# A change to a kernel

A Trainium2 kernel in Tile. Each change is traced through the code before it is run; then its result is given, and at the end why.

## The inputs

From the reference program:

~~~python
D_MODEL = 1024
BATCH = 1
SEQ = 1024
DEPTH = 1
DEC_BATCH = 8
DEC_SEQ = 8
PAST_LEN = 8192
PAGE_SIZE = 128
SGU_WIDTH = D_MODEL
SGU_GROUPS = 4
SGU_CHUNK = 128
MLSTM_WIDTH = D_MODEL
MLSTM_HEADS = 4
MLSTM_DK = MLSTM_WIDTH // MLSTM_HEADS
MLSTM_DV = MLSTM_WIDTH // MLSTM_HEADS
MLSTM_CHUNK = 128
POOL_WIDTH = D_MODEL
POOL_WINDOWS = (2, 4, 8, 16)
POOL_GROUPS = 4
POOL_BUF = 15
N_BRANCH = 3
EPS = 1e-6
IN_SIZES = (N_BRANCH * D_MODEL, SGU_WIDTH, SGU_WIDTH, SGU_WIDTH,
            MLSTM_WIDTH, MLSTM_WIDTH, MLSTM_WIDTH, MLSTM_WIDTH, MLSTM_WIDTH,
            MLSTM_HEADS, MLSTM_HEADS, POOL_WIDTH, POOL_WIDTH)
N_IN = sum(IN_SIZES)
kernel_name = "gated_sgu_mlstm_pool_decoder_step"
_first_inputs = setup_inputs
_narrow_inputs = setup_inputs
~~~

The reference program's inputs, by name, type and shape:

~~~text
x_prompt: float32 [1, 1024, 1024]
x_sample: float32 [8, 8, 1024]
c_prompt: float32 [1, 1024]
c_sample: float32 [8, 1024]
state_mlstm_C: float32 [1, 8, 4, 256, 256]
state_mlstm_n: float32 [1, 8, 4, 256]
state_mlstm_m: float32 [1, 8, 4]
state_pool: float32 [1, 8, 15, 1024]
w_mod: float32 [1, 1024, 3072]
b_mod: float32 [1, 3072]
norm_g: float32 [1, 1024]
w_in: float32 [1, 1024, 13320]
b_if: float32 [1, 8]
sgu_ln_g: float32 [1, 1024]
sgu_ln_b: float32 [1, 1024]
w_sgu: float32 [1, 4, 128, 128]
b_sgu: float32 [1, 4, 128]
mlstm_norm_g: float32 [1, 1024]
w_pool: float32 [1, 4, 256, 256]
pool_scale: float32 [1, 1024]
w_br_a: float32 [1, 1024, 1024]
w_br_b: float32 [1, 1024, 1024]
w_br_c: float32 [1, 1024, 1024]
w_out: float32 [1, 1024, 1024]
final_norm_g: float32 [1024]
~~~

## The kernel

This version passes the check below. Parts that the changes do not touch are left out, as marked.

~~~python
import numpy as np
import concourse.bacc as bacc
import concourse.bass as bass
import concourse.tile as tile
from concourse import mybir
from concourse.bass_utils import run_bass_kernel_spmd
F32 = mybir.dt.float32
F32R = mybir.dt.float32r
AF = mybir.ActivationFunctionType
ALU = mybir.AluOpType
PSUM = bass.MemoryType.PSUM
DRAM = bass.MemoryType.DRAM
D = 1024
TP = 1024
NB = 8
TS = 64
T = TP + TS
NH = 4
KT = 8
EPS = 1e-6
# ... lines 21 to 27 left out
PW = 264
HT = 272
MG7 = 5
PACE = 1.5
class Stream:
# ... lines 33 to 41 left out
        self.live = 0
# ... lines 43 to 46 left out
    def add(self, src, cols=256, seven=False):
# ... lines 48 to 55 left out
    def raw(self, name):
        self.live += 1
        return self.kb.wraw.tile([128, 528], F32, tag="raw", name=self.kb.nm(name))
    def load(self):
        if self.nload >= len(self.loads):
            return
        p, q = self.loads[self.nload]
        t = p["raw"][q] = self.raw("raw")
        if p["seven"]:
            kh, f = ((0, 0), (0, 1), (1, 1), (1, 0))[q]
            self.kb.nc.sync.dma_start(t[:, :512], p["src"][kh, f])
        else:
            c = p["cols"]
            self.kb.nc.sync.dma_start(t[:, : 2 * c].rearrange("p (k c) -> p k c", c=c), p["src"][:, q * 2 : q * 2 + 2, :])
        self.nload += 1
    def fetch(self, want):
        while self.nload < min(want, len(self.loads)):
            if self.live >= self.RAW - 1 and self.nload >= self.steps[self.nprep][2]:
                p, j, _ = self.steps[self.nprep]
# ... lines 75 to 77 left out
    def flush(self):
        if self.pending is not None:
            lo, src, hi = self.pending
            self.pending = None
            self.kb.V.tensor_tensor(out=lo, in0=src, in1=hi.bitcast(F32), op=ALU.subtract)
    def step(self):
# ... lines 84 to 89 left out
        raw = p["raw"]
        n = 512 if p["seven"] else 2 * p["cols"]
        V = kb.V
# ... lines 93 to 110 left out
        hi, lo = (kb.wsp.tile([128, 528], F32R, tag="u", name=kb.nm(x))[:, :n] for x in ("whi", "wlo"))
# ... lines 112 to 124 left out
        if self.pending is not None and any(self.pending[0] is u[1] for u in p["u"][:n]):
# ... lines 126 to 132 left out
class Builder:
# ... lines 134 to 138 left out
        self.V = tc.nc.vector
        self.A = tc.nc.scalar
        self.G = tc.nc.gpsimd
        self.PE = tc.nc.tensor
        self.S = tc.nc.sync
# ... lines 144 to 149 left out
    def nm(self, s):
        self.uid += 1
        return f"{s}_{self.uid}"
    def slot(self, shape, dt=F32, name="s"):
        n = int(np.prod(shape[1:]))
        assert n <= SW, shape
        t = self.slots.tile([128, SW], dt, tag="s", name=self.nm(name))
        v = t[: shape[0], :n]
        if len(shape) == 3:
            v = v.rearrange("p (a b) -> p a b", b=shape[2])
        elif len(shape) == 4:
            v = v.rearrange("p (a b c) -> p a b c", b=shape[2], c=shape[3])
        return v
    def ps(self):
        return self.psum.tile([128, 512], F32, tag="ps", name=self.nm("ps"))
    def const(self, shape, name, dt=F32):
        return self.consts.tile(shape, dt, name=name)
    def cload(self, key, shape=None, src=None):
        src = self.i[key] if src is None else src
        t = self.const(list(shape or src.shape), "c_" + key)
        self.S.dma_start(t, src)
        return t
    def split(self, src, hi, lo):
        self.A.copy(hi, src)
        self.V.tensor_tensor(out=lo, in0=src, in1=hi.bitcast(F32), op=ALU.subtract)
# ... lines 175 to 181 left out
        self.V.scalar_tensor_tensor(out=t, in0=y, scalar=-0.5, in1=x, op0=ALU.mult, op1=ALU.mult)
        self.V.tensor_tensor(out=t, in0=t, in1=y, op=ALU.mult)
        self.V.scalar_tensor_tensor(out=y, in0=t, scalar=1.5, in1=y, op0=ALU.add, op1=ALU.mult)
# ... lines 185 to 202 left out
    def prep_some(self, panel, u, total):
        self.st.flush()
        want = -(-NQ * (u + 2) // max(1, total - 1))
        nxt = self.st.queue.index(panel) + 1
# ... lines 207 to 246 left out
    def a_panel(self, panel, acts, stack, evac, cols=256, order=range(9)):
# ... lines 248 to 250 left out
        for u, t in enumerate(order):
            p = self.ps()
            if t < 8:
                ts = slice(t * 128, t * 128 + 128)
                for k in range(KT):
                    ah, al = acts[k]
                    for j, (a, w) in enumerate(((ah, 0), (ah, 1), (al, 0))):
                        self.PE.matmul(p[:, :cols], a[:, ts], part(panel, w, k, cs),
                                       start=(k == 0 and j == 0), stop=(k == KT - 1 and j == 2))
# ... lines 260 to 262 left out
            else:
                for k in range(KT):
                    for j in range(2):
                        self.PE.matmul(p[:, :cols], stack[:, k, :], part(panel, j, k, cs),
                                       start=(k == 0 and j == 0), stop=(k == KT - 1 and j == 1))
                r = self.tmp.tile([64, PW], F32, tag="smp", name=self.nm("smp"), bufs=2)
                self.A.copy(r[:, :cols], p[64:128, :cols])
# ... lines 270 to 275 left out
    def seven(self, panel, B, evac, scale=None):
        V, A, PE, st = self.V, self.A, self.PE, self.st
        bank = {}
        for x, ns in (("p", (1, 2)), ("y", (5, 3)), ("x", (6,)), ("z", (7, 4))):
            t = self.pairs.tile([128, 2, 512], F32, tag=x, name=self.nm(x))
# ... lines 281 to 283 left out
        def temp(name):
            return self.tmp.tile([128, 2 * HT], F32, tag="tt", name=self.nm(name), bufs=5).rearrange("p (g n) -> p g n", g=2)
# ... lines 286 to 290 left out
        for i, n in enumerate(self.ORDER):
            st.need(panel, i + 1)
            wh, wl = panel["u"][i]
            for g in range(2):
                gs = slice(g * HT, g * HT + HT)
                for j in range(4):
                    bh, bl = B[n][j]
                    ks = slice(j * 128, j * 128 + 128)
                    for m, (w, b) in enumerate(((wh, bh), (wh, bl), (wl, bh))):
                        PE.matmul(bank[n][:, g, :HT], w[:, ks], b[:, gs], start=(n in (1, 5, 6, 7) and j == 0 and m == 0),
                                  stop=(j == 3 and m == 2), skip_group_check=True)
            st.units -= 1
            if n == 1:
                u = temp("u")
                if scale is None:
                    A.copy(u, cut(1))
# ... lines 307 to 324 left out
            for _ in range(2):
# ... lines 326 to 331 left out
    def build(self):
        tc = self.tc
        with (
            tc.tile_pool(name="consts", bufs=1) as self.consts,
            tc.tile_pool(name="wraw", bufs=Stream.RAW) as self.wraw,
            tc.tile_pool(name="wsp", bufs=2 * Stream.UNITS) as self.wsp,
            tc.tile_pool(name="tmp", bufs=3) as self.tmp,
            tc.tile_pool(name="slots", bufs=34) as self.slots,
            tc.tile_pool(name="dram", bufs=1, space=DRAM) as self.dram,
# ... lines 341 to 345 left out
    def body(self):
        i = self.i
        self.st = st = Stream(self)
# ... lines 349 to 368 left out
        self.vd = self.dtile([T, D], "vd")
        self.od = self.dtile([T, D], "od")
        self.zd = [self.dtile([128, T], f"zd{f}") for f in range(8)]
        self.uzd = self.dtile([8, 128, T], "uzd")
        self.vad = self.dtile([T, D], "vad")
# ... lines 374 to 380 left out
        self.gated = self.dtile([9, D], "gated")
        tc = self.tc
        with tc.tile_pool(name="psumA", bufs=8, space=PSUM) as self.psum:
            self.start()
        with tc.tile_pool(name="pairs", bufs=1, space=PSUM) as self.pairs:
            self.seven_panels()
        with tc.tile_pool(name="psumB", bufs=8, space=PSUM) as self.psum:
            self.inputs_of_mixers()
            self.merge_gates()
            self.finish()
    def start(self):
        i, V, A, G, PE, S = self.i, self.V, self.A, self.G, self.PE, self.S
        smp = slice(TP, T)
        bview = lambda ap: ap.rearrange("p (b j) -> p b j", j=8)
        bcol = lambda ap: ap.unsqueeze(2).to_broadcast([128, 8, 8])
        cnt = {}
# ... lines 397 to 403 stand in the diff
            n = nxt("ml")
            raws[n] = [self.slot([128, 4, 256], name="ss") for _ in range(2)]
            for j in range(2):
                S.dma_start(raws[n][j], i["w_mod"][panels[n]][:, 4 * j : 4 * j + 4, :])
        def x_load():
            k = nxt("xl")
            xs[k] = self.slot([128, T], name="x")
            S.dma_start(xs[k], i["xT"][k])
        cT = self.const([128, KT, 9], "cT")
        S.dma_start(cT, i["cT"])
        bmod = self.cload("bmodT")
        ng = self.cload("norm_gT")
        zero = self.zero = self.const([128, 64], "zero")
        G.memset(zero, 0.0)
        def keep_warm(n=4):
            p = self.ps()
            for _ in range(n):
                PE.matmul(p[:64, :64], zero, zero, start=True, stop=True)
        keep_warm(20)
        self.mhalf = self.const([128, 16], "mhalf")
# ... lines 424 to 434 stand in the diff
        rs = self.const([128, 9], "rs")
# ... lines 436 to 450 stand in the diff
                if n < 4:
                    V.tensor_scalar(am[:, k, :], v, bmod[:, 1, k : k + 1], ng[:, k : k + 1], ALU.add, ALU.mult)
                else:
# ... lines 454 to 470 stand in the diff
            hi = self.slot([128, T], F32R, name="xhi")
            A.activation(hi[:, :TP], x[:, :TP], AF.Copy, scale=am[:, k, 0:1])
            V.tensor_tensor(out=bview(x[:, smp]), in0=bview(x[:, smp]), in1=bcol(am[:, k, 1:9]), op=ALU.mult)
            A.copy(hi[:, smp], x[:, smp])
            xsp[k] = [hi, None]
        def x_low():
            k = nxt("xlo")
            x = xs[k]
            hi = xsp[k][0]
            lo = xsp[k][1] = self.slot([128, T], F32R, name="xlo")
            V.scalar_tensor_tensor(out=lo[:, :TP], in0=x[:, :TP], scalar=am[:, k, 0:1], in1=hi[:, :TP].bitcast(F32),
                                   op0=ALU.mult, op1=ALU.subtract)
            V.tensor_tensor(out=lo[:, smp], in0=x[:, smp], in1=hi[:, smp].bitcast(F32), op=ALU.subtract)
        def mms(part):
            n = nxt(part)
            w, k = (w0, w1)[n // KT], n % KT
            if part == "high" and k == 0:
                sums.append([self.ps() for _ in range(6)])
            ah, al = xsp[k]
            for u in range(6):
                f, (g0, m) = u // 3, GROUPS[u % 3]
                fs = slice(f * 128, f * 128 + 128)
                for j, (ww, a) in enumerate(((1, al),) if part == "low" else ((1, ah), (0, ah))):
                    PE.matmul(sums[-1][u][:, :m], self.st.part(w, 1 - ww, k, fs), a[:, g0 : g0 + m],
                              start=(k == 0 and part == "high" and j == 0), stop=(k == KT - 1 and part == "low"))
# ... lines 496 to 502 stand in the diff
            V.tensor_scalar(ms[:, :8], p[:, :8], 1.0 / D, EPS, ALU.mult, ALU.add)
            V.tensor_scalar(ms[:64, 8:9], p[:64, 8:9], 1.0 / D, EPS, ALU.mult, ALU.add)
            self.rsqrt(rs, ms, rt)
            rb.append(self.slot([128, T], name="rb"))
        def rms_rows():
            b = nxt("rr")
            t0, t1 = ((0, 4), (4, 9))[b]
            ps = [self.ps() for _ in range(-(-(t1 - t0) // 4))]
            for t in range(t0, t1):
                m = 128 if t < 8 else 64
                o = (t - t0) % 4 * 128
                PE.matmul(ps[(t - t0) // 4][:, o : o + m], rs[:m, t : t + 1].to_broadcast([m, 128]), self.ident[:m, :m],
                          start=True, stop=True)
            for q, p in enumerate(ps):
                o = (t0 + 4 * q) * 128
                n = min(t1 * 128, o + 512, T) - o
                A.copy(rb[0][:, o : o + n], p[:, :n])
        def h_scale():
            k = nxt("hs")
            x = xs[k]
            V.scalar_tensor_tensor(out=x[:, :TP], in0=x[:, :TP], scalar=am[:, k, 0:1], in1=rb[0][:, :TP], op0=ALU.mult,
                                   op1=ALU.mult)
            V.tensor_tensor(out=x[:, smp], in0=x[:, smp], in1=rb[0][:, smp], op=ALU.mult)
            V.tensor_tensor(out=bview(x[:, smp]), in0=bview(x[:, smp]), in1=bcol(sm[:, k, 1:9]), op=ALU.add)
        def h_make():
            k = nxt("hm")
            x = xs[k]
# ... lines 530 to 532 left out
            self.split(x, hh, hl)
            self.h.append((hh, hl))
# ... lines 535 to 537 left out
        def shift_split():
            self.scs2 = self.slot([128, KT, 64], F32R, name="scs2")
            V.tensor_copy(self.scs2, zero.unsqueeze(1).to_broadcast([128, KT, 64]))
            A.copy(self.scs2[:, :, 0:9], sm)
            V.tensor_tensor(out=self.scs2[:, :, 32:41], in0=sm, in1=self.scs2[:, :, 0:9].bitcast(F32), op=ALU.subtract)
        def shift_mm():
            w = (w0, w1)[nxt("sh")]
            p = self.ps()
            for k in range(KT):
                for j in range(2):
                    PE.matmul(p[:64, :256], self.scs2[:, k, :], self.st.part(w, j, k, slice(0, 256)),
                              start=(k == 0 and j == 0), stop=(k == KT - 1 and j == 1))
            t = self.tmp.tile([64, PW], F32, tag="smp", name=self.nm("smp"), bufs=2)
            A.copy(t[:, :256], p[:64, :256])
            turned.append(t)
            self.st.units -= 4
        def shift_turn():
            t = turned.pop(0)
            p = self.ps()
            for j in range(2):
                PE.matmul(p[:, j * 16 : j * 16 + 9], t[:, j * 128 : j * 128 + 128], self.sel, start=True, stop=True)
            r = self.tmp.tile([128, 2, 9], F32, tag="sw", name=self.nm("sw"), bufs=2)
            V.tensor_copy(r, p[:, 0:32].rearrange("p (f x) -> p f x", x=16)[:, :, 0:9])
            sw.append(r)
        def raw_rows():
            r = [self.slot([128, T], name="row") for _ in range(2)]
            for u in range(6):
# ... lines 565 to 570 left out
                else:
                    A.copy(d, sums[-1][u][:, :n])
            rows.append(r)
        def finish_rows(n):
            shift_turn()
            yield
            for f in range(2):
                r = rows[n][f]
                if n == 0:
                    V.tensor_tensor(out=r, in0=r, in1=rb[0], op=ALU.mult)
                A.activation(r[:, :TP], r[:, :TP], AF.Identity, bias=sw[n][:, f, 0:1])
                V.tensor_tensor(out=bview(r[:, smp]), in0=bview(r[:, smp]), in1=bcol(sw[n][:, f, 1:9]), op=ALU.add)
                G.dma_start(self.qd[2 * n + f], r)
                yield
            rows[n] = None
            if n == 0:
# ... lines 587 to 601 stand in the diff
        self.B = {n: [None] * 4 for n in range(1, 8)}
        self.t2 = {}
        self.t4 = {}
        self.side = [finish_rows(0), finish_rows(1)] + [self.gen_factors(j) for j in range(4)]
        self.pace = 2
        self.b_panel(self.pan["q", 2], self.h, self.evac_rows(2, self.qd))
        while len(self.side) > 2:
            self.advance(self.side)
# ... lines 610 to 616 left out
        self.xs = None
        self.pace = 1
    def gen_factors(self, j):
        V, A = self.V, self.A
        W = 2 * HT
        a, b = self.xs.pop(j), self.xs.pop(j + 4)
        a0, a1, b0, b1 = a[:, :W], a[:, W:], b[:, :W], b[:, W:]
        V.tensor_tensor(out=a0, in0=a1, in1=a0, op=ALU.subtract)
        V.tensor_tensor(out=a1, in0=b1, in1=a1, op=ALU.subtract)
        yield
        V.tensor_tensor(out=b1, in0=b1, in1=a0, op=ALU.subtract)
        V.tensor_tensor(out=b0, in0=b0, in1=b1, op=ALU.subtract)
        yield
        t13 = [self.slot([128, T], F32R, name="t13") for _ in range(2)]
        self.split(a, *t13)
        yield
        if j % 2 == 0:
            self.t2[j // 2] = [self.slot([128, T], F32R, name="t2") for _ in range(2)]
        half = slice((j % 2) * W, (j % 2) * W + W)
        t2 = [t[:, half] for t in self.t2[j // 2]]
        self.split(b1, *t2)
        self.t4[j] = b0
        lo, up = slice(0, W), slice(W, T)
        both = lambda t, s: tuple(x[:, s] for x in t)
        self.B[1][j] = both(self.h[j], lo)
        self.B[2][j] = both(self.h[j + 4], lo)
        self.B[3][j] = both(self.h[j + 4], up)
        self.B[4][j] = both(self.h[j], up)
        self.B[5][j] = both(t13, lo)
# ... lines 646 to 648 left out
    def put_t4(self, j):
        self.split(self.t4.pop(j), *self.B[4][j])
    def seven_panels(self):
        V, A, G, S = self.V, self.A, self.G, self.S
        W = 2 * HT
        view = lambda t: t.rearrange("p (g n) -> p g n", g=2)
        for nm_, n in self.SEVEN:
            if nm_ != "za":
                rows = {}
            def row(f, t, rows=rows):
                if f not in rows:
                    rows[f] = [self.slot([128, T], name="row"), 0]
# ... lines 661 to 665 left out
            def evac(f, t, src, nm_=nm_):
                d = row(f, t)
                if nm_ == "k":
                    if (f, t) == (0, 0):
                        A.mul(d, src, 0.0625)
                    else:
                        A.copy(d, src)
# ... lines 673 to 678 left out
                else:
                    x = self.tmp.tile([128, W], F32, tag="tt", name=self.nm("ev"), bufs=5)
# ... lines 681 to 690 left out
        self.hs = self.slot([128, KT, 128], F32R, name="hstack")
        for k in (4, 5, 6, 7, 0, 1, 2, 3):
            hh, hl = self.h[k]
            A.copy(self.hs[:, k, 0:64], hh[:, TP:T].bitcast(F32))
            G.tensor_copy(self.hs[:, k, 64:128], hl[:, TP:T].bitcast(F32))
        self.B = None
    def evac_rows(self, n, dst):
        st = {}
        def evac(f, g, ps):
            g0, w = GROUPS[g]
            if f not in st:
                st[f] = [self.slot([128, T], name="row"), 0]
            self.A.copy(st[f][0][:, g0 : g0 + w], ps)
            st[f][1] += 1
            if st[f][1] == 3:
                self.G.dma_start(dst[2 * n + f], st.pop(f)[0])
        return evac
# ... lines 708 to 741 stand in the diff
        i, V, A, G, S = self.i, self.V, self.A, self.G, self.S
        self.w_sguT = self.slot([128, NH, 128], name="sgc")
        self.bsgu = self.slot([128, 8, 128], name="bsgu")
        S.dma_start(self.w_sguT, i["w_sguT"])
        self.w_sguS = self.cload("w_sguS")
        cm = self.slot([128, 128], name="keep")
        S.dma_start(cm, i["keep"])
        cms = self.slot([64, 64], name="keepS")
        S.dma_start(cms, i["keepS"])
        for j in range(2):
# ... lines 752 to 758 stand in the diff
        self.n0 = self.cload("state_nT")
        self.ngc = self.cload("mnorm_gT")
        self.psc = self.cload("pool_scaleT")
        self.invc = self.const([128, NH, 16], "invc")
        S.dma_start(self.invc, i["invcnt"].partition_broadcast(128))
        for g in range(NH):
            V.tensor_tensor(out=self.w_sguT[:, g, :], in0=self.w_sguT[:, g, :], in1=cm, op=ALU.mult)
            V.tensor_tensor(out=self.w_sguS[:, g, :], in0=self.w_sguS[:, g, :], in1=cms, op=ALU.mult)
# ... lines 767 to 772 left out
        self.gsb = self.const([128, 9, 8], "gsb")
        for n in range(4):
            self.a_panel(self.pan["v", n], self.h, self.hs, self.evac_tok(n, self.vd, "copy"),
# ... lines 776 to 781 left out
    def evac_tok(self, n, dst, kind):
        V, A = self.V, self.A
        st = {}
        def evac(t, src):
# ... lines 786 to 790 left out
            if kind == "copy":
                if m == 64:
                    V.tensor_copy(out, v)
                else:
                    A.copy(out, v)
# ... lines 796 to 799 left out
            if src.shape[1] > 256:
                A.copy(self.gsb[:m, t, :], src[:, 256:264])
# ... lines 802 to 808 left out
    def gen_sgu(self):
        i, V, A, G, PE, S = self.i, self.V, self.A, self.G, self.PE, self.S
        lg = self.slot([128, D], name="lng")
        lb = self.slot([128, D], name="lnb")
        S.dma_start(lg, i["sgu_ln_g"].partition_broadcast(128))
        S.dma_start(lb, i["sgu_ln_b"].partition_broadcast(128))
        mv = self.const([128, 9, 2], "ln_mv")
        var = self.const([128, 9], "ln_var")
        rs = self.const([128, 9], "ln_rs")
        rt = self.const([128, 9], "ln_rt")
        def load(t):
            m = 128 if t < 8 else 64
            a = self.slot([128, D], name="va")
            S.dma_start(a[:m], self.vad[t * 128 : t * 128 + m])
            return a
        def stats(t, a):
            m = 128 if t < 8 else 64
            b6 = self.tmp.tile([128, 2, 6], F32, tag="b6", name=self.nm("b6"))
# ... lines 827 to 829 left out
            V.tensor_scalar(var[:m, t : t + 1], mv[:m, t, 1:2], EPS, None, ALU.add)
            self.rsqrt_start(rs[:m, t : t + 1], var[:m, t : t + 1])
        def norm(t, a):
            m = 128 if t < 8 else 64
            self.rsqrt_end(rs[:m, t : t + 1], var[:m, t : t + 1], rt[:m, t : t + 1])
            V.tensor_scalar(a[:m], a[:m], mv[:m, t, 0:1], rs[:m, t : t + 1], ALU.subtract, ALU.mult)
# ... lines 836 to 841 left out
        def mix(t, a, b):
            m = 128 if t < 8 else 64
            p = self.ps()
            for j in range(4):
                f = 4 * b + j
                w = self.w_sguT[:, f // 2, :] if t < 8 else self.w_sguS[:, f // 2, :]
                PE.matmul(p[:, j * 128 : j * 128 + m], a[:m, f * 128 : f * 128 + 128], w, start=True, stop=True)
            return p
        def bias(t, s, b, p):
# ... lines 851 to 854 left out
            else:
                for j in range(4):
                    f = 4 * b + j
                    V.scalar_tensor_tensor(
                        out=s[:, f, :m].rearrange("p (c t) -> p c t", t=8),
                        in0=p[:, j * 128 : j * 128 + m].rearrange("p (c t) -> p c t", t=8), scalar=0.5,
                        in1=self.bsgu[:, f, 0:8].unsqueeze(1).to_broadcast([128, 8, 8]), op0=ALU.mult, op1=ALU.add)
        a, nxt = load(0), load(1)
# ... lines 863 to 866 left out
        stats(1, nxt)
# ... lines 868 to 870 left out
        for t in range(9):
            m = 128 if t < 8 else 64
            ts = slice(t * 128, t * 128 + m)
            s = self.slot([128, 8, 128], name="s")
            uz = self.slot([128, 8, 128], name="uz")
            S.dma_start(uz[:, :, :m], self.uzd[:, :, ts].rearrange("f p t -> p f t"))
            p0 = mix(t, a, 0)
            if t < 8:
                norm(t + 1, nxt)
# ... lines 880 to 882 left out
            after = load(t + 2) if t < 7 else None
            if t < 8:
                shift(t + 1, nxt)
# ... lines 886 to 888 left out
            G.dma_start(self.yd[0][:, :, ts].rearrange("f p t -> p f t"), s[:, :, :m])
            if after is not None:
                stats(t + 2, after)
            a, nxt = nxt, after
# ... lines 893 to 895 left out
    def gen_gates(self):
        i, V, A, G, PE, S = self.i, self.V, self.A, self.G, self.PE, self.S
        row = lambda nm_: self.slot([NH, T], name=nm_)
        kp, ng = row("kp"), row("ngr")
        S.dma_start(kp, i["rst"])
        S.dma_start(ng, i["rstneg"])
        ir, fr = row("ir"), row("fr")
        for which, dst in ((0, ir), (1, fr)):
            for b in range(3):
                p = self.ps()
                n = 0
                for t in range(b * 4, min(9, b * 4 + 4)):
                    m = 128 if t < 8 else 64
                    PE.transpose(p[:NH, n : n + m], self.gsb[:m, t, which * 4 : which * 4 + 4], self.ident[:m, :m])
# ... lines 910 to 913 left out
        V.scalar_tensor_tensor(out=ab, in0=fr, scalar=-1.0, in1=fr, op0=ALU.mult, op1=ALU.max)
        A.activation(ab, ab, AF.Exp, scale=-1.0)
        yield
        A.activation(ab, ab, AF.Ln, bias=1.0)
        V.scalar_tensor_tensor(out=fr, in0=fr, scalar=0.0, in1=ab, op0=ALU.min, op1=ALU.subtract)
# ... lines 919 to 922 left out
        V.tensor_tensor(out=ir, in0=ir, in1=b, op=ALU.subtract)
# ... lines 924 to 927 left out
        mc = self.const([NH, 17], "mc")
# ... lines 929 to 951 left out
        V.tensor_tensor(out=dec, in0=mc[:, :16], in1=me, op=ALU.subtract)
        A.activation(dec, dec, AF.Exp)
        G.dma_start(self.decd, dec)
        V.tensor_tensor(out=mns, in0=me[:, 8:16], in1=b[:, TP + 7 : T : 8], op=ALU.add)
# ... lines 956 to 963 left out
        V.tensor_tensor(out=b, in0=b, in1=m, op=ALU.add)
        A.activation(b, b, AF.Exp, scale=-1.0)
# ... lines 966 to 992 left out
    def pool_branch(self):
        i, V, A, G, S = self.i, self.V, self.A, self.G, self.S
# ... lines 995 to 997 left out
        for g in range(4):
# ... lines 999 to 1022 left out
            def gen_pool(g=g, w=w, pbs=pbs, pss=pss, wsl=wsl):
                pooled = {}
                gates = {}
                for f in range(2):
                    pb, sb = pbs[f], pss[f]
                    cur, cs = pb, sb
                    bufs = [self.slot([128, 16 + TP], name="pa") for _ in range(2 if w > 2 else 1)]
# ... lines 1030 to 1053 left out
                    hi = self.slot([128, T], F32R, name="phi")
                    lo = self.slot([128, T], F32R, name="plo")
# ... lines 1056 to 1083 left out
    def merge_gates(self):
        V, A, G, S = self.V, self.A, self.G, self.S
# ... lines 1086 to 1107 left out
        self.raws = []
# ... lines 1109 to 1114 left out
    def prep_load(self, x):
# ... lines 1116 to 1118 left out
        lo = self.slot([128, T], F32R, name="ylo")
        raw = lo.bitcast(F32)
        self.S.dma_start(raw, self.ybd[k] if x == 1 else self.yd[x][k])
        if x == 1:
# ... lines 1123 to 1125 left out
            raw = z
        self.raws.append((raw, lo))
    def prep_split(self, x):
        if self.raws:
            raw, lo = self.raws.pop(0)
            hi = self.slot([128, T], F32R, name="yhi")
# ... lines 1132 to 1140 left out
    def lstm_tail(self, c, m, t1, st6, den, h0=0, nh=NH):
        V, G = self.V, self.G
# ... lines 1143 to 1147 left out
        V.tensor_tensor(out=r, in0=den[:m, :nh], in1=self.cols[:m, 1, c, h0 : h0 + nh], op=ALU.max)
        V.reciprocal(r, r)
        V.tensor_tensor(out=v, in0=r, in1=r, op=ALU.mult)
        V.tensor_tensor(out=v, in0=v, in1=mv[:m, :nh, 1], op=ALU.mult)
# ... lines 1152 to 1155 left out
        V.tensor_tensor(out=rs, in0=rs, in1=r, op=ALU.mult)
# ... lines 1157 to 1159 left out
    def lstm_out(self, m, t1, t0):
        V, G, PE = self.V, self.G, self.PE
# ... lines 1162 to 1177 left out
    def gen_prompt(self):
        V, A, G, PE, S = self.V, self.A, self.G, self.PE, self.S
        C = [self.slot([128, 2, 2, 258], name="C") for _ in range(2)]
        def loads(s):
            c, hp = divmod(s, 2)
            x = dict(s=s, c=c, hp=hp, t0=c * 128)
            ts = slice(c * 128, c * 128 + 128)
# ... lines 1185 to 1218 left out
            x["ps"] = self.ps()
# ... lines 1220 to 1232 left out
            V.tensor_tensor(out=E, in0=x["ps"][:, :256].rearrange("p (h t) -> p h t", t=128), in1=E, op=ALU.mult)
# ... lines 1234 to 1285 left out
        nxt = loads(0)
# ... lines 1287 to 1291 left out
        for s in range(17):
# ... lines 1293 to 1302 left out
            if x:
                weigh(x)
                nxt = loads(s + 1) if s < 15 else None
# ... lines 1306 to 1332 left out
    def gen_sample(self):
        i, V, A, G, PE, S = self.i, self.V, self.A, self.G, self.PE, self.S
# ... lines 1335 to 1344 left out
        V.tensor_tensor(out=rb[:m, 0], in0=rb[:m, 0], in1=self.masks.unsqueeze(1).to_broadcast([m, NH, m]), op=ALU.add)
# ... lines 1346 to 1356 left out
        V.tensor_tensor(out=E[:, 1], in0=p[:m, : NH * m].rearrange("p (h t) -> p h t", t=m), in1=E[:, 0], op=ALU.mult)
# ... lines 1358 to 1401 left out
        def load(n):
            if n >= 16:
                return
            h, b2 = divmod(n, 4)
            Ct = pair[n] = self.slot([128, 2, 2, 258], name="C0")
            for b in range(2):
                S.dma_start(Ct[:, b, :, 0:256], i["state_C"][2 * b2 + b, h].rearrange("(d p) e -> p d e", p=128))
            G.tensor_copy(Ct[:, :, :, 256], self.n0[:, h, 2 * b2 : 2 * b2 + 2, :])
            G.memset(Ct[:, :, :, 257:258], 0.0)
# ... lines 1411 to 1430 left out
            u = self.tmp.tile([64, PW], F32, tag="smp", name=self.nm("smp"), bufs=2)
# ... lines 1432 to 1442 left out
        for x in range(32):
# ... lines 1444 to 1462 left out
            if bb % 2:
                G.tensor_copy(no[:, h, bb - 1 : bb + 1, :], pair.pop(x // 2)[:, :, :, 256])
                load(x // 2 + 2)
            if bb == 7:
                kms.pop(h)
# ... lines 1468 to 1483 left out
    def finish(self):
        i, V, A, G, S = self.i, self.V, self.A, self.G, self.S
# ... lines 1486 to 1490 left out
        for xi, x in enumerate((2, 0, 1)):
            for n in range(4):
                mg = {}
                def load(f, x=x, xi=xi, n=n, mg=mg):
                    mg[f] = self.slot([128, T], name="mgr")
                    S.dma_start(mg[f], self.mgd[x * 8 + 2 * n + f])
                    if xi == 2:
                        merged[2 * n + f] = self.slot([128, T], F32R, name="merged")
                        S.dma_start(merged[2 * n + f].bitcast(F32), self.merd[2 * n + f])
                def evac(f, g, ps, x=x, xi=xi, n=n, mg=mg, load=load):
                    g0, w = GROUPS[g]
                    ft = 2 * n + f
                    if f not in mg:
                        load(f)
# ... lines 1505 to 1510 left out
                    elif xi == 2:
                        lo = merged[ft]
                        d = mg[f]
                        V.tensor_tensor(out=m, in0=lo[:, g0 : g0 + w].bitcast(F32), in1=m, op=ALU.add)
                        if g == 0:
                            mh[ft] = (self.slot([128, T], F32R, name="mhi"), lo)
                        if n == 3:
                            self.split(d[:, g0 : g0 + w], mh[ft][0][:, g0 : g0 + w], lo[:, g0 : g0 + w])
                        elif g == 2:
                            self.split(d, mh[ft][0], lo)
                acts = self.acts[x]
                if n == 2 and xi == 0:
                    self.side2.append(self.prep_y(0))
                if n == 3 and xi == 1:
                    self.drain()
                    self.side2.append(self.prep_y(1))
# ... lines 1527 to 1538 left out
        acts = [mh[k] for k in range(KT)]
        mstack = self.slot([128, KT, 128], F32R, name="mstack")
        for k in range(KT):
            A.copy(mstack[:, k, 0:64], acts[k][0][:, TP:].bitcast(F32))
            A.copy(mstack[:, k, 64:128], acts[k][1][:, TP:].bitcast(F32))
        gp = self.slot([128, D], name="gp")
        S.dma_start(gp, self.gated[0].partition_broadcast(128))
        gs = self.slot([64, D], name="gs")
        for b in range(8):
            S.dma_start(gs[b * 8 : b * 8 + 8], self.gated[1 + b].partition_broadcast(8))
        fg = self.slot([128, D], name="fg")
        S.dma_start(fg, i["final_norm_g"].partition_broadcast(128))
        xo = []
        for t in range(9):
            m = 128 if t < 8 else 64
            r = self.slot([128, D], name="xo")
            S.dma_start(r[:m], i["x_tok"][t * 128 : t * 128 + m])
            xo.append(r)
        ssq = self.const([128, 9, 4], "ssq")
        fin = self.const([128, 9, 4], "fin")
        def final(t, stage):
# ... lines 1560 to 1562 left out
            if stage == 0:
                V.tensor_reduce(s, ssq[:m, t, :], mybir.AxisListType.X, ALU.add)
                V.tensor_scalar(v, s, 1.0 / D, EPS, ALU.mult, ALU.add)
# ... lines 1566 to 1577 left out
        for n in range(4):
            cs = slice(n * 256, n * 256 + 256)
            def evac(t, src, n=n, cs=cs):
# ... lines 1581 to 1586 left out
                tt = self.tmp.tile([128, 2 * HT], F32, tag="tt", name=self.nm("tt"), bufs=5)
                V.tensor_tensor(out=tt[:m, :256], in0=gt[:m, cs], in1=src, op=ALU.mult)
                V.tensor_tensor(out=x, in0=x, in1=tt[:m, :256], op=ALU.add)
                t2 = self.tmp.tile([128, 2 * HT], F32, tag="tt", name=self.nm("tt"), bufs=5)
                A.activation(t2[:m, :256], x, AF.Square, accum_out=ssq[:m, t, n : n + 1])
# ... lines 1592 to 1598 left out
_BLOCKS = (("mg", 0, 12), ("u", 3072, 4), ("va", 4096, 4), ("za", 5120, 4), ("q", 6144, 4), ("k", 7168, 4),
           ("v", 8192, 4), ("ob", 9216, 4), ("zb", 10240, 4), ("p", 11272, 4), ("zc", 12296, 4))
_PANEL = {}
_n = 0
for _name, _c0, _cnt in _BLOCKS:
    _PANEL[_name] = _n
    _n += _cnt
Builder.PANEL = _PANEL
Builder.SEVEN = tuple((b, n) for b in ("k", "zb", "zc") for n in range(4)) + tuple(
# ... lines 1608 to 1617 stand in the diff
    f = np.float32
    L = {}
    tok = np.concatenate([a["x_prompt"][0], a["x_sample"].reshape(TS, D)], 0)
    L["x_tok"] = tok
    L["xT"] = tok.T.reshape(8, 128, T)
    c = np.concatenate([a["c_prompt"], a["c_sample"]], 0)
    L["cT"] = c.T.reshape(8, 128, 9).transpose(1, 0, 2)
    wm = a["w_mod"][0]
    sel = np.zeros((64, 9), f)
    sel[np.arange(9), np.arange(9)] = 1.0
    sel[32 + np.arange(9), np.arange(9)] = 1.0
    L["sel"] = sel
    def panels(w):
        n = w.shape[1] // 256
        return w.reshape(8, 128, n, 256).transpose(2, 1, 0, 3)
# ... lines 1633 to 1639 stand in the diff
    L["w_in"] = panels(np.concatenate([wi[:, c0 : c0 + 256 * n] for _, c0, n in _BLOCKS], 1))
    c0 = {b: c for b, c, _ in _BLOCKS}
    w7 = np.concatenate([wi[:, c0[b] : c0[b] + 1024] for b in ("k", "zb", "zc", "u", "za")]
                        + [wi[:, : 256 * MG7]], 1)
    L["w_in7"] = w7.reshape(2, 4, 128, 20 + MG7, 2, 128).transpose(3, 0, 4, 2, 1, 5).reshape(20 + MG7, 2, 2, 128, 512)
    v0 = np.concatenate([wi[:, 8192:8448], wi[:, 11264:11272]], 1)
    L["w_v0"] = v0.reshape(8, 128, 264).transpose(1, 0, 2)
    L["w_br"] = np.concatenate([panels(a[n][0]) for n in ("w_br_a", "w_br_b", "w_br_c")], 0)
# ... lines 1648 to 1660 left out
    L["w_pool"] = a["w_pool"][0].reshape(4, 2, 128, 256).transpose(0, 2, 1, 3)
    L["b_ifT"] = a["b_if"][0].reshape(2, NH).T
    L["state_C"] = a["state_mlstm_C"][0]
    L["state_nT"] = a["state_mlstm_n"][0].reshape(8, NH, 2, 128).transpose(3, 1, 0, 2)
    L["state_mT"] = a["state_mlstm_m"][0].T
    L["state_poolT"] = a["state_pool"][0].transpose(2, 0, 1).reshape(8, 128, 8, PB)
    L["ident"] = np.eye(128, dtype=f)
# ... lines 1668 to 1683 left out
_OUTS = {"y": (T, D), "C_p": (NH, 256, 256), "n_p": (128, NH, 2), "m_p": (NH, 1), "pool_p": (128, 8, PB),
         "C_s": (NB, NH, 256, 256), "n_s": (128, NH, 8, 2), "m_s": (NH, 8), "pool_s": (128, 8, 8, PB),
         "sgu": (TS, D)}
def kernel(**inputs):
    L = _layout(inputs)
# ... lines 1689 to 1699 left out
    return (
        g["y"][:TP].reshape(1, TP, D),
        g["y"][TP:].reshape(NB, 8, D),
        g["C_p"].reshape(1, 1, NH, 256, 256),
        g["n_p"].transpose(1, 2, 0).reshape(1, 1, NH, 256),
        g["m_p"].reshape(1, 1, NH),
        g["pool_p"].transpose(2, 1, 0).reshape(1, 1, PB, D),
        g["C_s"].reshape(1, NB, NH, 256, 256),
        g["n_s"].transpose(2, 1, 3, 0).reshape(1, NB, NH, 256),
        g["m_s"].T.reshape(1, NB, NH),
        g["pool_s"].transpose(2, 3, 1, 0).reshape(1, NB, PB, D),
        g["sgu"].reshape(1, NB, 8, D),
    )
~~~

## The check

Each version is built for the chip and then run in the instruction-level simulator with its race detector on. The run must end, and the outputs must be finite and agree with the reference within bounds. A version can fail by a data race, a semaphore race, a deadlock, NaN or inf, wrong values, a read of memory that it has not written, or a refusal by the build. The simulator fills memory that was never written with NaN and refuses most reads of bytes that still belong to an earlier tile. Tile gives a tile its slot at its first write; tiles of one tag take their slots in the order in which the code first writes them, while other ready work may be reordered; a deadlock over slots is found when the kernel is built. The race detector takes semaphore waits and drains, with what follows from them, as order. Queue order serves between TensorE's matmuls and transposes, except in the row-tile case below; on another engine it does not order a compute instruction's write after an earlier compute instruction's read, whatever the distance. It also counts as data races, when nothing orders them, two engines on one PSUM bank and 32-partition quadrant, reads included; two matmuls from different row tiles of one tiling mode into one bank and quadrant; and two Pool instructions in which different Q7 cores both read or both write the same 16 partitions, the cores being counted from each operand's start partition. A wait on an engine's compute instruction covers its earlier compute instructions. Most reads of SBUF or PSUM bytes last written under another tensor's name are refused, padding included.

## Change 1, to the kernel above

~~~diff
--- before.py
+++ after.py
@@ -397,7 +397,7 @@
         def nxt(key):
             cnt[key] = cnt.get(key, 0) + 1
             return cnt[key] - 1
-        raws, xs, sqs, xsp = {}, {}, {}, {}
+        raws, xs, xsp, wsp, pmod = {}, {}, {}, {}, {}
         self.xs = xs
         panels = (4, 5, 6, 7, 0, 1, 2, 3)
         def mod_load():
@@ -424,11 +424,16 @@
         G.memset(self.mhalf, -0.5)
         ones = self.const([128, 1], "ones")
         G.memset(ones, 1.0)
+        scs = self.slot([128, KT, 64], F32R, name="scs")
+        V.tensor_copy(scs, zero.unsqueeze(1).to_broadcast([128, KT, 64]))
         sc = self.sc = self.const([128, KT, 9], "sc")
         A.activation(sc, cT, AF.Tanh, scale=0.5)
         V.scalar_tensor_tensor(out=sc, in0=sc, scalar=1.0, in1=cT, op0=ALU.add, op1=ALU.mult)
         V.tensor_scalar(sc, sc, 0.5, None, ALU.mult)
+        A.copy(scs[:, :, 0:9], sc)
+        V.tensor_tensor(out=scs[:, :, 32:41], in0=sc, in1=scs[:, :, 0:9].bitcast(F32), op=ALU.subtract)
         V.tensor_scalar(bmod[:, 1, :], bmod[:, 1, :], 1.0, None, ALU.add)
+        self.sel = self.cload("sel")
         am = self.const([128, KT, 9], "am")
         sm = self.const([128, KT, 9], "sm")
         acc = []
@@ -436,15 +441,33 @@
         w0, w1 = self.pan["q", 0], self.pan["q", 1]
         sums, rows, turned, sw, rb = [], [], [], [], []
         self.h = []
-        def mod():
+        def mod_split():
+            n, j = divmod(nxt("ms"), 2)
+            hi = self.slot([128, 4, 256], F32R, name="ssh")
+            lo = self.slot([128, 4, 256], F32R, name="ssl")
+            self.split(raws[n][j], hi, lo)
+            wsp.setdefault(n, []).append((hi, lo))
+            if j:
+                raws.pop(n)
+        def mod_mul():
             n = nxt("mm")
-            raw = raws.pop(n)
+            p = pmod[n] = self.ps()
+            w = wsp.pop(n)
+            for kk in range(KT):
+                for j in range(2):
+                    PE.matmul(p[:64, :256], scs[:, kk, :], w[kk // 4][j][:, kk % 4, :], start=(kk == 0 and j == 0),
+                              stop=(kk == KT - 1 and j == 1))
+        def mod_copy():
+            n = nxt("mc")
+            t = self.tmp.tile([64, PW], F32, tag="smp", name=self.nm("smp"), bufs=2)
+            A.copy(t[:, :256], pmod[n][:64, :256])
+            pmod[n] = t
+        def mod_turn():
+            n = nxt("mt")
+            t = pmod.pop(n)
             p = self.ps()
             for j in range(2):
-                v = p[:, j * 16 : j * 16 + 9]
-                for kk in range(KT):
-                    PE.matmul(v, raw[kk // 4][:, kk % 4, j * 128 : j * 128 + 128], sc[:, kk, :], start=(kk == 0),
-                              stop=(kk == KT - 1))
+                PE.matmul(p[:, j * 16 : j * 16 + 9], t[:, j * 128 : j * 128 + 128], self.sel, start=True, stop=True)
             for j in range(2):
                 k = 2 * (n % 4) + j
                 v = p[:, j * 16 : j * 16 + 9]
@@ -454,17 +477,13 @@
                     V.tensor_scalar(sm[:, k, :], v, bmod[:, 0, k : k + 1], None, ALU.add)
         def square():
             k = nxt("sq")
-            sqs[k] = self.slot([128, T], name="sq")
-            A.activation(sqs[k], xs[k], AF.Square)
-        def square_sum():
-            k = nxt("us")
-            sq = sqs.pop(k)
             if k == 0:
-                acc.append(self.ps())
-            for t in range(9):
-                m = 128 if t < 8 else 64
-                PE.matmul(acc[0][:m, t : t + 1], sq[:, t * 128 : t * 128 + m], ones, start=(k == 0 and t == 0),
-                          stop=(k == KT - 1), skip_group_check=True)
+                acc.append(self.slot([128, T], name="acc"))
+                A.activation(acc[0], xs[k], AF.Square)
+            else:
+                sq = self.slot([128, T], name="sq")
+                A.activation(sq, xs[k], AF.Square)
+                V.tensor_tensor(out=acc[0], in0=acc[0], in1=sq, op=ALU.add)
         def x_high():
             k = nxt("xh")
             x = xs[k]
@@ -496,7 +515,11 @@
             if n >= KT and part == "low":
                 xsp[k] = None
         def rms():
-            p = acc.pop()
+            p = self.ps()
+            for t in range(9):
+                m = 128 if t < 8 else 64
+                PE.matmul(p[:m, t : t + 1], acc[0][:, t * 128 : t * 128 + m], ones, start=True, stop=True)
+            acc.clear()
             ms = self.const([128, 9], "ms")
             rt = self.const([128, 9], "rt")
             V.memset(ms, 1.0)
@@ -587,15 +610,14 @@
                 self.scs2 = None
                 rb.clear()
         ops = {
-            "1": mod_load, "2": x_load, "3": self.st.load, "w": keep_warm, "M": mod, "Q": square, "U": square_sum,
+            "1": mod_load, "2": x_load, "3": self.st.load, "w": keep_warm, "S": mod_split, "M": mod_mul, "C": mod_copy, "T": mod_turn, "Q": square,
             "H": x_high, "L": x_low, "W": self.st.step, "P": lambda: mms("high"), "R": lambda: mms("low"),
             "e": rms, "f": rms_rows, "v": h_scale, "m": h_make, "z": shift_split, "s": shift_mm, "r": raw_rows,
         }
         self.st.ahead = 1
         for n, what in enumerate((self.PLAN_0 + self.PLAN_1).replace(" ", "")):
             ops[what]()
-            if n == 5:
-                self.sel = self.cload("sel")
+            if n == 12:
                 self.ident = self.cload("ident")
         self.st.ahead = 3
         self.st.defer = True
@@ -708,34 +730,42 @@
     def gen_gate(self):
         i, V, S, PE = self.i, self.V, self.S, self.PE
         row = self.slot([9, D], name="gate")
-        ga = self.const([128, KT, 9], "ga")
+        bm = self.slot([9, D], name="bgate")
+        S.dma_start(bm, i["bmodg"].partition_broadcast(9))
         def load(n):
             if n == 4:
                 return None
-            w = [self.slot([128, 4, 256], name="wg") for _ in range(2)]
+            w = []
             for j in range(2):
-                S.dma_start(w[j], i["w_mod"][8 + n][:, j * 4 : j * 4 + 4, :])
+                raw = self.slot([128, 4, 256], name="wg")
+                S.dma_start(raw, i["w_mod"][8 + n][:, j * 4 : j * 4 + 4, :])
+                w.append([raw, None, None])
             return w
+        scs = self.slot([128, KT, 64], F32R, name="scs")
+        V.tensor_copy(scs, self.zero.unsqueeze(1).to_broadcast([128, KT, 64]))
+        self.A.copy(scs[:, :, 0:9], self.sc)
+        V.tensor_tensor(out=scs[:, :, 32:41], in0=self.sc, in1=scs[:, :, 0:9].bitcast(F32), op=ALU.subtract)
         nxt = load(0)
         yield
         for n in range(4):
-            w, nxt = nxt, load(n + 1)
+            w = nxt
+            for j in range(2):
+                w[j][1:] = [self.slot([128, 4, 256], F32R, name="wgs") for _ in range(2)]
+                self.split(*w[j])
+                yield
+            nxt = load(n + 1)
+            yield
             p = self.ps()
-            for j in range(2):
-                for k in range(KT):
-                    PE.matmul(p[:, j * 16 : j * 16 + 9], w[k // 4][:, k % 4, j * 128 : j * 128 + 128], self.sc[:, k, :],
-                              start=(k == 0), stop=(k == KT - 1))
-                yield
-            for j in range(2):
-                V.tensor_scalar(ga[:, 2 * n + j, :], p[:, j * 16 : j * 16 + 9], self.bmodg[:, 2 * n + j : 2 * n + j + 1], 0.5,
-                                ALU.add, ALU.mult)
-        yield
-        for b in range(2):
-            p = self.ps()
-            for k in range(4):
-                PE.transpose(p[:9, k * 128 : k * 128 + 128], ga[:, 4 * b + k, :], self.ident)
-            V.tensor_copy(row[:, 512 * b : 512 * b + 512], p[:9, :512])
+            for k in range(KT):
+                for j in (1, 2):
+                    PE.matmul(p[:64, :256], scs[:, k, :], w[k // 4][j][:, k % 4, :],
+                              start=(k == 0 and j == 1), stop=(k == KT - 1 and j == 2))
+            r = row[:, n * 256 : n * 256 + 256]
+            self.A.copy(r, p[32:41, :256])
+            V.tensor_tensor(out=r, in0=r, in1=p[0:9, :256], op=ALU.add)
+            V.tensor_tensor(out=r, in0=r, in1=bm[:, n * 256 : n * 256 + 256], op=ALU.add)
             yield
+        V.tensor_scalar(row, row, 0.5, None, ALU.mult)
         self.G.dma_start(self.gated, row)
         yield
     def inputs_of_mixers(self):
@@ -752,7 +782,6 @@
             S.dma_start(self.bsgu.rearrange("p (g j) t -> p g j t", j=2)[:, :, j, :], i["b_sgu"].partition_broadcast(128))
         self.maskp = self.cload("maskp")
         self.masks = self.cload("masks")
-        self.bmodg = self.cload("bmodgT")
         self.bmask = self.cload("bmask")
         self.bif = self.cload("b_ifT")
         self.sm0 = self.cload("state_mT")
@@ -1608,10 +1637,10 @@
     (b, n) for n in range(4) for b in ("u", "za")) + tuple(("mg", n) for n in range(MG7))
 Builder.PANEL7 = {b: 4 * n for n, b in enumerate(("k", "zb", "zc", "u", "za", "mg"))}
 Builder.PLAN_0 = (
-    "1223w 1223QQwMHHWLLw 1223UUQQMPHHWPLLRR 1223UUQQMPHHWPLLRR 13UUQQMPHHWPLLRR 13UUWPPRRe"
+    "1223w 1223wQQSSwMCTHHWLLw SSMC1223QQTPHHWPLLRR SSMC1223QQTPHHWPLLRR SSMC13QQTPHHWPLLRR 13WPPRRe"
 )
 Builder.PLAN_1 = (
-    "r13WMfPR fW13MPRvm PRvmWPRvmM 33PRvm33PRvmMzs PRvmWWPRvmsWW vmr"
+    "r3WPR 1SSMCPRffTvm 1SSMCPRWvmPRT SSMC3vmPRWvmPRT SSMC3vmPRvmPRTzs 3vm3vmsWWWWr"
 )
 def _layout(x):
     a = {k: np.asarray(v) for k, v in x.items()}
@@ -1633,7 +1662,7 @@
     L["w_mod"] = panels(wm)
     bm = a["b_mod"][0]
     L["bmodT"] = bm[:2048].reshape(2, 8, 128).transpose(2, 0, 1)
-    L["bmodgT"] = bm[2048:].reshape(8, 128).T
+    L["bmodg"] = bm[2048:]
     feat = lambda v: v.reshape(8, 128).T
     L["norm_gT"] = feat(a["norm_g"][0])
     wi = a["w_in"][0]
~~~

### Trace

**Step 1. Hunks in order.**
- Dicts: `sqs` goes; `wsp`, `pmod` arrive.
- New slot tile `scs` [128,8,64] F32R, zeroed, with high columns 0:9 and low columns 32:41; `self.sel` is loaded early.
- `mod` becomes `mod_split` (two F32R slots per half panel), `mod_mul` (one `ps` bank), `mod_copy` (`smp`, bufs=2), `mod_turn` (one `ps` bank).
- `square` accumulates in slot `acc`; `square_sum` goes.
- `rms` does nine matmuls from `acc` into a fresh bank.
- The op table changes, and `ident` loads at n == 12.
- `gen_gate`: split weights, a [64,256] product, slots `bm` and `scs`; `ga` and the transposes go.
- `bmodgT` becomes `bmodg`; both plans change.

**Step 2. `scs` and its operands.** Are columns 9:32 and 41:64 written before PE reads them? `V.tensor_copy(scs, zero.unsqueeze(1)...)` covers all 512 columns, `zero` is memset in the lines after its creation, and `A.copy(scs[:, :, 0:9], sc)` follows the computation of `sc`. The low part is `sc` minus the rounded high part. Tile makes those overlapping writes wait. Nothing unwritten is read.

**Step 3. Mod arithmetic.** `mod_mul` gives p[a] = hi(sc[a])·(whi+wlo) and p[32+a] = lo(sc[a])·(whi+wlo), K=128, 64 output partitions, 256 fp32 = 1 KiB of one bank. One group: start at kk=0, j=0; stop at kk=7, j=1. `mod_copy` writes t[:, :256]; `mod_turn` reads columns 0:128 and 128:256, all written. `sel` has ones at (a,a) and (32+a,a), so the result is the sum of both halves, transposed to [128,9]. Rows with a zero in `sel` hold exact zeros. The two `start=True` matmuls in `mod_turn` share a bank, but each is complete alone; by the Trainium skill's PSUM page `first_mm` clears bits, not data, so columns 0:9 survive. The values agree with the removed product.

**Step 4. Sums of squares.** k=0 writes `acc` whole; k=1..7 add `sq`. `rms` then contracts partitions with `ones`: for t=0..7 m=128, t=8 m=64. Each matmul has start and stop on its own column, so the cleared bits harm no open group. Readers take p[:, :8] and p[:64, 8:9], exactly what is written. Q precedes H for each k in the plan, so `x[:, smp]` is still unscaled when squared.

**Step 5. Plan counts.**
- PLAN_0: 1 ×6, 2 ×8, S ×8, M, C and T ×4 each, Q ×8, H ×8, L ×8, P ×8, R ×8, W ×5, one e.
- PLAN_1: 1 ×2, S ×8, M, C and T ×4, P and R ×8, f ×2, v and m ×8, W ×7, z, s ×2, r ×2.

Totals: 8 loads, 16 splits, 8 of M/C/T. T number 1 precedes the first HH (am k=0,1), T2 the next, and so on. T5 gives sm k=0,1 before the first v; T6 comes before v3, T7 before v5, T8 before v7 and z. Each weight step covers two k: W5 is panel 1's first, W6 precedes P9 (k=0), W7 precedes P13 (k=4), W8 precedes P15 (k=6). Every use follows its producer.

**Step 6. Weight stream.** Explicit loads number 11 against 12 steps. Does the twelfth W find a raw tile? The opening lines of `step` are left out; `fetch` and `ahead` suggest a refill, but this rests on unseen code. Units: eight before the first s, 4 after, 0 after the second, then WWWW gives 4. The old plan also held eight before its first s, so the peak does not grow.

**Step 7. PSUM banks.** Six `sums` are live from P1 to r, leaving two. M's bank ends at C; T's bank ends at its V reads. `rms` takes one. The second `f` takes two: 6+2 = 8, M having been copied by C already. `smp` holds at most one modulation tile, then two shift tiles after T8. No cycle.

**Step 8. Slots, 34 of one tag.** Live counts in code order, with a slot taken at first write:
- After the first group's LL: x 4, xsp 4, scs, acc, raws 2 = 12.
- After the fourth group's LL: x 8, xsp 16, scs, acc, raws 2 = 28.
- After the next group's load: 30; `e` ends `acc`, 29; r adds rows, 31; R9 ends xsp[0], 29.
- n=4: load 31, the first split 33 then 32, the second 34 then 33, M brings 29. It just fits.
- PR 27, `rb` 28, m 30.
- n=5: load 32, the first split 34 then 33, the second asks for 35.

Is the 35th a deadlock? The tile left waiting is `ssl` of the second half, whose raw cannot go until it is written. But matmuls kk=0..3 of `mod_mul` read only `w[0]`, both parts already written, and a free bank exists. They do not depend on the blocked write, being other ready work; when they finish, both tiles of the first half are released. The blocked write then proceeds. It is a stall, not a cycle, closed by `w[kk // 4][j]`.

Later trips are lower: n=6 peaks at 32 from 28, n=7 at 30 from 26, then 23 after all R, scs and raws, and 29 after the last r.

**Step 9. `gen_gate`.** `self.split(*w[j])` receives raw, hi, lo in the right order; `w[k // 4][j]` for j in (1, 2) picks hi and lo. `A.copy(r, p[32:41, :256])` starts at a quadrant and lands in partitions 0:9; V then adds p[0:9], one PSUM input only, ordered after the copy through `r`. Bias: `bm[2048:]`, 1024 values in natural order, broadcast over nine rows, matches panels 8..11. Final ×0.5 matches the old (v+b)·0.5. `row` is complete before `G.dma_start(self.gated, row)`.

**Step 10. `gen_gate` slots and length.** Peak is row, bm, scs, four split tiles and two next raws = 9, where the old one had 5. Neighbours are in left-out lines, so the total cannot be formed. Seen live there: h 16, hs = 17, giving 26 with this. Yields rise from 13 to 18.

**Step 11. Removed names.** No printed reader of `bmodgT`, `self.bmodg`, `ga` or `sqs` remains. `ident` loads at index 12, before the first `f`. `sel` loads before the plan starts.

**Step 12. Weighing.** No printed line yields a wrong value, race or unwritten read. The riskiest access is the low half written in `mod_split` for n=5, the 35th slot, which the first-half matmuls free. Remaining risk is slot pressure around `gen_gate`. The forecast is a pass, with deadlock the next most likely result.

Verdict before the run: it passes the check (chance of passing: 80 in 100).

### Result

The version passed the check. It also gave the right result on a Trainium2 chip.

## Why change 1 passed

A near version deadlocked:

~~~text
DeadlockException: Deadlock detected!
Tile row_101_632 (needed by I-636, InstTensorCopy from kernel.py::588) is waiting for a slot of tag 's' of pool 'slots' (bufs=34); all of that tag's slots are held by row_100_631, scs_2_170, ss_98_624, ss_99_625, x_11_205, x_12_207, x_36_305, x_37_307, x_5_190, x_60_407, x_61_409, x_6_192, xhi_23_255, xhi_24_259, xhi_48_338, xhi_49_342, xhi_66_434, xhi_67_438, xhi_82_526, xhi_83_530, xlo_27_267, xlo_28_270, xlo_52_362, xlo_53_365, xlo_70_458, xlo_71_461, xlo_87_552, xlo_88_555, xt_89_570, xt_90_572, xt_91_574, xt_95_618, xt_96_620, xt_97_622.
[cut]
~~~

From that version to this one (the hunks that bear on the fault; 6 others are left out):

~~~diff
--- before.py
+++ after.py
@@ -477,14 +476,13 @@
                 else:
                     V.tensor_scalar(sm[:, k, :], v, bmod[:, 0, k : k + 1], None, ALU.add)
-        def tok_load():
-            t = nxt("tl")
-            m = 128 if t < 8 else 64
-            toks.append(self.slot([128, D], name="xt"))
-            S.dma_start(toks[t][:m], i["x_tok"][t * 128 : t * 128 + m])
-        def tok_square():
-            t = nxt("ts")
-            m = 128 if t < 8 else 64
-            A.activation(toks[t][:m], toks[t][:m], AF.Square, accum_out=ssq[:m, t : t + 1])
-            toks[t] = None
+        def square():
+            k = nxt("sq")
+            if k == 0:
+                acc.append(self.slot([128, T], name="acc"))
+                A.activation(acc[0], xs[k], AF.Square)
+            else:
+                sq = self.slot([128, T], name="sq")
+                A.activation(sq, xs[k], AF.Square)
+                V.tensor_tensor(out=acc[0], in0=acc[0], in1=sq, op=ALU.add)
         def x_high():
             k = nxt("xh")
@@ -606,5 +611,5 @@
                 rb.clear()
         ops = {
-            "1": mod_load, "2": x_load, "3": self.st.load, "w": keep_warm, "S": mod_split, "M": mod_mul, "C": mod_copy, "T": mod_turn, "5": tok_load, "6": tok_square,
+            "1": mod_load, "2": x_load, "3": self.st.load, "w": keep_warm, "S": mod_split, "M": mod_mul, "C": mod_copy, "T": mod_turn, "Q": square,
             "H": x_high, "L": x_low, "W": self.st.step, "P": lambda: mms("high"), "R": lambda: mms("low"),
             "e": rms, "f": rms_rows, "v": h_scale, "m": h_make, "z": shift_split, "s": shift_mm, "r": raw_rows,
@@ -1626,8 +1638,8 @@
 Builder.PANEL7 = {b: 4 * n for n, b in enumerate(("k", "zb", "zc", "u", "za", "mg"))}
 Builder.PLAN_0 = (
-    "1223w 1223wSSwMCTHHWLLw SSMC2213TPHHWPLLRR SSMC2213TPHHWPLLRR SSMC555TPHHWPLLRR 5553WPPRR5551666"
+    "1223w 1223wQQSSwMCTHHWLLw SSMC1223QQTPHHWPLLRR SSMC1223QQTPHHWPLLRR SSMC13QQTPHHWPLLRR 13WPPRRe"
 )
 Builder.PLAN_1 = (
-    "r666SS13WPRMC 666efPRfTSS1MC vmPRT3WvmPRSS1MC vmPRT3WvmPRSSMC 3vmPRTzsvm3PRWW vmsWWvmr"
+    "r3WPR 1SSMCPRffTvm 1SSMCPRWvmPRT SSMC3vmPRWvmPRT SSMC3vmPRvmPRTzs 3vm3vmsWWWWr"
 )
 def _layout(x):
~~~

The tightest resource is tag `s`, 34 slots. In the near version six x_tok tiles stand in it when the first `r` runs: its plan loads nine with "5", squares three in "666", and writes "r" before the next "666". The message fits: 8 x, 8 xhi, 8 xlo, scs, two ss, six xt and row_100 make 34, and row_101 is a 35th. Why the later squares did not free a slot is not shown; likely they could not overtake the blocked row.

The passing version keeps no token tiles. `A.activation(acc[0], xs[k], AF.Square)` and `V.tensor_tensor(out=acc[0], in0=acc[0], in1=sq, op=ALU.add)` leave one long-lived accumulator, and `e` stands before `r`. At that `r` the count is 8 x, 16 xsp, scs, four raws and two rows: 31. The rule, 34 slots per tag taken at first write, comes from the code, the check and the message.

The values hold because `rms` contracts `acc` with `ones`, each column written by one complete matmul, and only written rows are read back.

The trace in hindsight. The forecast was right. Step 8 decided it, with steps 3 to 5. Two figures in step 8 are false: "n=6 peaks at 32 from 28" should be 31 (30, 29, 31, 30), and "n=7 at 30 from 26" should be 29. Its count at the first `r`, 31, is right. In step 10, "where the old one had 5" is false too: the old `row` was first written after the loop, when all weight tiles had been read, so the old peak was 4 (two weight tiles and the two next ones).

Its 35th slot at n=5 recounts, on the assumption that `h_make` takes two slots, which left-out lines hide. The pass shows no deadlock there, but not that the first-half matmuls freed the slot; the near version had freeing squares later in the code and still deadlocked. Steps 6 and 10 rested on left-out lines; the pass settles that the twelfth weight step and `gen_gate` fit.

To carry over. When a scheduling plan adds tiles to a shared tag, count the live tiles at each first write in code order, and where the count goes beyond `bufs`, check that the work that frees a slot is not held behind the blocked write.
